# A change to a kernel

A Trainium2 kernel in raw Bass. Each change is traced through the code before it is run; then its result is given, and at the end why.

## The inputs

From the reference program:

~~~python
D_MODEL = 1024
BATCH = 1
SEQ = 512
DEPTH = 1
D_MIX = D_MODEL
CONV_CH = D_MIX // 2
CONV_WIDTH = 31
FOX_HEADS = 8
FOX_HEAD_DIM = 64
FOX_WIDTH = FOX_HEADS * FOX_HEAD_DIM
Q_BLOCK = 128
N_MEM = 256
MEM_HEADS = 4
MEM_HEAD_DIM = 128
MEM_INNER = MEM_HEADS * MEM_HEAD_DIM
D_FF = 4 * D_MODEL
EPS = 1e-6
NEG_INF = -1e30
IN_COLS = 2 * CONV_CH + 3 * FOX_WIDTH + FOX_HEADS
DEPTH_2 = 2
N_MIXERS = 2
N_MLA_LAYERS = (DEPTH_2 + 1) // N_MIXERS
N_HYENA_LAYERS = DEPTH_2 // N_MIXERS
MLA_HEADS = 8
QK_NOPE_DIM = 128
QK_ROPE_DIM = 64
V_HEAD_DIM = 128
Q_LORA_RANK = 384
KV_LORA_RANK = 256
MLA_IN_DIM = Q_LORA_RANK + KV_LORA_RANK + QK_ROPE_DIM
ROPE_THETA = 10000.0
HYENA_ORDER = 2
HYENA_EMB_DIM = 33
HYENA_FILTER_WIDTH = 64
HYENA_FAST_DECAY = 0.3
HYENA_SLOW_DECAY = 1.5
HYENA_TARGET = 1e-2
SHORT_CONV_WIDTH = 3
D_FF_2 = 2816
FFN_CONV_WIDTH = 3
NORM_EPS = 1e-5
RMS_EPS = 1e-6
DEEPNORM_ALPHA = (2.0 * DEPTH_2) ** 0.25
DEEPNORM_BETA = (8.0 * DEPTH_2) ** -0.25
def setup_inputs(seed=0):
    out = dict(first_inputs(seed))
    for name, value in second_inputs(seed + 1).items():
        if name != "x":
            out[name + "_2"] = value
    return out
def setup_inputs(seed=0):
    import zlib
    import numpy as np
    out = dict(_drawn_inputs(seed))
    spreads = {}
    factors = {'mla_g_q_2': 8.0,
     'mla_g_kv_2': 8.0,
     'hy_freq_2': 4.566,
     'hy_d_bias_2': 4.884,
     'ln1_b_2': 2.675}
    for name, (base, spread) in spreads.items():
        noise = np.random.default_rng([zlib.crc32(name.encode()), seed]).standard_normal(out[name].shape)
        drawn = base * np.exp(spread * noise) if base else spread * noise
        out[name] = __import__('jax').numpy.asarray(drawn.astype(out[name].dtype))
    for name, factor in factors.items():
        out[name] = (out[name] * factor).astype(out[name].dtype)
    return out
~~~

## The kernel

This version passes the check below. Parts that the changes do not touch are left out, as marked.

~~~python
from contextlib import ExitStack
import numpy as np
import concourse.bass as bass
from concourse import mybir
F = mybir.dt.float32
R = mybir.dt.float32r
I32 = mybir.dt.int32
ALU = mybir.AluOpType
ACT = mybir.ActivationFunctionType
AX = mybir.AxisListType.X
S = 512
D = 1024
# ... lines 13 to 77 left out
UNITS = [(sgn, o, c, rb) for o in range(2) for sgn in range(2) for c in range(2) for rb in range(2)]
class Quiet:
    def then_inc(self, sem, n):
        return self
QUIET = Quiet()
class Values:
# ... lines 84 to 87 left out
    def up(self, sem, *names, by=1):
        n = self.count[id(sem)] = self.count.get(id(sem), 0) + by
        for name in names:
            self.value[name] = (sem, n)
        return sem, by
    def now(self, sem):
        return sem, self.count.get(id(sem), 0)
    def at(self, *name):
        if not self.final:
            return None, 0
        return self.value[name]
class Lane:
    def __init__(self, eng):
        self.eng, self.passed = eng, {}
    def wait_ge(self, sem, value):
        if self.eng is None or self.passed.get(id(sem), 0) >= value:
            return
        self.eng.wait_ge(sem, value)
        self.passed[id(sem)] = value
    def mm(self, out, lhs, rhs, start, stop, shared=False):
        if self.eng is None:
            return QUIET
        if shared:
            return self.eng.matmul(out, lhs, rhs, start=start, stop=stop, skip_group_check=True)
        return self.eng.matmul(out, lhs, rhs, start=start, stop=stop)
    def mm3(self, out, lh, ll, rh, rl, start, stop, shared=False):
        self.mm(out, ll, rh, start, False, shared)
        self.mm(out, lh, rl, False, False, shared)
        return self.mm(out, lh, rh, False, stop, shared)
# ... lines 117 to 126 left out
    def copy(self, out, src, scale=1.0):
        return self.act(out, src, ACT.Copy, scale)
# ... lines 129 to 140 left out
    def low(self, out, src, high):
        return self.tt(out, src, high.bitcast(F), ALU.subtract)
# ... lines 143 to 158 left out
        self.n, self.order, self.slot, self.before = n, [], {}, {}
# ... lines 160 to 162 left out
        self.before[name] = self.order[k - self.n] if k >= self.n else None
# ... lines 164 to 208 left out
def build(nc, t):
    es = ExitStack()
    BASE = 16512
    def sb(name, kb, shape, dt=F):
        return nc.alloc_sbuf_tensor_at(name, shape, dt, offset=BASE + int(kb * 1024))
    def sem(name):
        return es.enter_context(nc.semaphore(name))
    with es:
        psum = [es.enter_context(nc.psum_tensor(f"ps{i}", [128, 512], F)) for i in range(8)]
        acc, act_tile, dve_tile, pool_tile = sem("acc"), sem("act_tile"), sem("dve_tile"), sem("pool_tile")
# ... lines 219 to 229 left out
        V = Values()
        up, at, now = V.up, V.at, V.now
# ... lines 232 to 239 left out
        IDT = sb("IDT", 75, [128, 128])
        ONE = sb("ONE", 75.5, [128, 128])
        IDR = sb("IDR", 76, [128, 128], R)
        MKR = sb("MKR", 76.5, [128, 128], R)
        SWAP = sb("SWAP", 76.5, [128, 128])
        SM = sb("SM", 77, [128, 256])
        TMP = [sb(f"TMP{i}", 78 + 2 * i, [128, 512]) for i in range(6)]
# ... lines 247 to 258 stand in the diff
        FH = sb("FH", A + 116.25, [128, 64], R)
        FL = sb("FL", A + 116.5, [128, 64], R)
        E0 = [TMP[4][0:1, :], TMP[5][0:1, :]]
        EB = sb("EB", 34, [16, 128])
        KD, XD = t["kd"], t["xd"]
        HH = sb("HH", A, [128, 8, 512], R)
        HL = sb("HL", A + 16, [128, 8, 512], R)
# ... lines 266 to 312 left out
        CQH = sb("CQH", A + 32, [128, 3, 512], R)
        CQL = sb("CQL", A + 38, [128, 3, 512], R)
        CVH = sb("CVH", A + 44, [128, 2, 512], R)
        CVL = sb("CVL", A + 48, [128, 2, 512], R)
# ... lines 317 to 349 left out
        def par(name, i=0, p=slice(0, 128)):
# ... lines 351 to 354 left out
        def bank(*group):
            return psum[bank_of[group]]
        def sums_of(nb, *group):
            return bank(*group)[:, 0:SUMW * nb:SUMW]
        def tmp(*name):
            return TMP[ring.slot[name]]
        def blk(i):
            return slice(128 * i, 128 * i + 128)
        def turning(o, j):
            return TMP[4 + j % 2] if o else tmp("zt", 0, j)
        def rows(o, m):
            return 2 + (CH["dft_z"][0] + m) % 2 if o and m < 2 else m % 2
        def half(c):
            return slice(512 * c, 512 * c + 512)
        def tokens(c):
            return slice(0, 512) if c is None else slice(256 * c, 256 * c + 256)
        def piece(c):
            return (0,) if c == 0 else ()
        def gated_here(o, m):
# ... lines 374 to 379 stand in the diff
            c = 128 if i == 1 else 0
            return bank("fs", h, max(i, 1))[:, c:c + 128 * (i + 1)]
        def turned(j):
            return slice((0, 512, 896)[j], (512, 896, 1280)[j])
        def tensor_program(pe):
            turn, held, tenant, begun = [0], set(), [None] * 8, set()
            def open_bank(*group, hold=False):
# ... lines 387 to 412 left out
            def column_sum(parts, nb=4, first=0):
                for group, ap, need, freed, done in parts:
                    ps = bank(*group) if group in begun else open_bank(*group, hold=True)
                    pe.wait_ge(*at(*need))
                    for b in range(nb):
                        ins = pe.mm(ps[:, SUMW * b:SUMW * b + SUMW], ap[:, blk(first + b)], ONE[:, 0:SUMW],
# ... lines 419 to 429 left out
            def spread(*group, slot, nb=4):
                ps = open_bank(*group)
                pe.wait_ge(*at("col", *group))
                for b in range(nb):
                    ins = pe.mm(ps[:, blk(b)], SM[:, slot + b:slot + b + 1].to_broadcast([128, 128]), IDT[:],
                                b == 0, b == nb - 1, shared=True)
                ins.then_inc(*up(acc, group))
            def keep_busy(products, n, *spent):
                wh, _ = place(n)
                pe.wait_ge(*at("w_high", n))
                for _ in range(products):
                    pe.mm(bank(*spent)[:], IDR[:], wh[:, 0:512], True, True, shared=True)
            def total(*group, ap, need, hold=False):
                ps = open_bank(*group, hold=hold)
                pe.wait_ge(*at(*need))
                pe.mm(ps[:], ONE[:], ap, True, True).then_inc(*up(acc, group))
            def gemm(group, chunks, KT, MT, operand, need, after=None, between=None, base=0, head=True, within=None,
                     halves=None, tail=None):
                def step(ps, m, k, wh, wl, h=None, *sub):
# ... lines 449 to 452 left out
                    return pe.mm3(ps[:, p], wh[:, col:col + 128], wl[:, col:col + 128], rh[:, p], rl[:, p],
# ... lines 454 to 509 left out
            for l in range(3):
                for c in range(2):
                    p = slice(256 * c, 256 * c + 256)
                    ps = open_bank("mlp", l, c)
                    pe.wait_ge(*at("f1"))
                    if l == 0:
                        pe.wait_ge(*at("zf"))
                        lhs, rhs = SM[0:33, 0:64], TMP[1][0:33, p]
                    else:
                        pe.wait_ge(*at("sin", l - 1, c))
                        lhs, rhs = SM[0:64, 64 * l:64 * l + 64], TMP[0 if l == 1 else 3][0:64, p]
                    pe.mm(ps[0:64, 0:256], lhs, rhs, True, True).then_inc(*up(acc, ("mlp", l, c)))
            def make_h(sgn, o, c, rb):
# ... lines 523 to 532 stand in the diff
                    for m in range(nm):
                        ps = open_bank("sp", o, kind, m, c)
                        for kt in range(2):
                            col = kt * 128 * nm + 128 * m + 1024 * part
                            q = 2 * (part ^ (m // 2)) + kt
                            pe.wait_ge(*at("hp", part, o, q, c))
                            ins = pe.mm3(ps[:], wh[:, col:col + 128], wl[:, col:col + 128], HPH[:, part, q, half(c)],
                                         HPL[:, part, q, half(c)], kt == 0, kt == 1)
                        last = [("w_used", n)] * (m == nm - 1 and c == 1 and o == 1 and kind != "c")
                        ins.then_inc(*up(acc, ("sp", o, kind, m, c), *last))
                        if between and m < 2:
                            between(c, m)
            for c in range(2):
                for rb in range(2):
                    make_h(0, 0, c, rb)
            spectrum(0, 0, "c", 0, 4, lambda c, rb: make_h(1, 0, c, rb))
            spectrum(1, 0, "x", 0, 1)
            spectrum(0, 0, "s", 1, 4, lambda c, rb: make_h(0, 1, c, rb))
            spectrum(0, 1, "c", 0, 4, lambda c, rb: make_h(1, 1, c, rb))
# ... lines 552 to 558 left out
            for k in range(8):
                pe.wait_ge(*at("hn", 0, k))
                ins = pe.mm3(ps[0:8, :], FH[:, 8 * k:8 * k + 8], FL[:, 8 * k:8 * k + 8], *feat(k), k == 0, k == 7)
# ... lines 562 to 564 left out
            def turn_f(n):
                if n == 0:
                    ps = open_bank("ft_")
                    pe.wait_ge(*at("fs_"))
                    for b in range(4):
                        ins = pe.turn(ps[:, 8 * b:8 * b + 8], FZ[:, blk(b)], IDT[0:8, 0:8])
# ... lines 571 to 581 left out
            for k in range(4):
                ins = pe.mm(ps[0:8, 128 * k:512], SM[:, 128 + 8 * k:136 + 8 * k], DG[:, 0:512 - 128 * k], k == 0, k == 3)
# ... lines 584 to 586 left out
            for c, n in enumerate(CH["win_v"]):
                wh, wl = chunk(n)
                for b in range(4):
                    for k in range(4):
                        kk = 4 * c + k
                        ins = pe.mm3(vb[b][:], HH[:, kk, blk(b)], HL[:, kk, blk(b)], wh[:, 512 * k:512 * k + 512],
# ... lines 593 to 598 left out
            def qk_tile(n):
# ... lines 600 to 603 left out
                for k in range(8):
                    col = (2 * k + n % 2) * 128
                    ins = pe.mm3(ps[:], wh[:, col:col + 128], wl[:, col:col + 128], *feat(k), k == 0, k == 7)
                ins.then_inc(*up(acc, ("qk", n), *[("w_used", CH["win_qk"][n // 2])] * (n % 2)))
            def fox_s(h):
                pb, j, ab, g = 64 * (h % 2), h // 2, 32 * (h % 4), h // 4
                hd = slice(pb, pb + 64)
                for i in (0, 2, 3):
                    open_bank("fs", h, max(i, 1))
                for i in range(4):
                    nk = 128 * (i + 1)
                    pe.mm(logits(h, i)[:, nk - 128:nk], IDR[:], MKR[:], i != 1, False, True)
                for q in range(4):
                    pe.wait_ge(*at("aug", q, g))
                for i in range(4):
                    pe.mm(logits(h, i), QA[ab:ab + 4, g, blk(i)], KA[ab:ab + 4, g, 0:128 * (i + 1)], False, False, True)
                pe.wait_ge(*at("q", j))
                pe.wait_ge(*at("k", j))
                for i in range(4):
                    nk = 128 * (i + 1)
                    ins = pe.mm3(logits(h, i), QH[hd, j, blk(i)], QL[hd, j, blk(i)], KH[hd, j, 0:nk], KL[hd, j, 0:nk],
# ... lines 625 to 637 left out
            def fox_pv(h):
                ps = open_bank("fo", h)
                for j in range(4):
                    q = slice(TOFS[j] + 128 * j, TOFS[j] + 512)
                    pe.wait_ge(*at("pt", h, min(j, 2)))
                    pe.wait_ge(*at("vv", j))
                    ins = pe.mm3(ps[:, 128 * j:512], VH[:, j, blk(h // 2)], VL[:, j, blk(h // 2)], PTH[:, q], PTL[:, q],
                                 j == 0, j == 3, shared=True)
                ins.then_inc(*up(acc, ("fo", h)))
            def mem_k(c, *tiles):
# ... lines 648 to 650 left out
                for k in range(8):
                    pe.wait_ge(*at("hm", k))
                    for m in tiles:
                        col = (2 * k + m) * 128
                        ins = pe.mm3(ps[m][:, 0:256], wh[:, col:col + 128], wl[:, col:col + 128], HMH[k],
# ... lines 656 to 686 left out
            def post(s, name):
                reserve("yp", s)
                close("yp", s)
                first = (("ys", s), DG, ("yacc", s, 5), None)
                last = (("ys", s), tmp(name, 7), ("ysq", s, 7), (name, 7))
                column_sum([(("ys", s), tmp(name, 6), ("ysq", s, 6), (name, 6), None),
                            (*(last if s == 3 else first), None), (*(first if s == 3 else last), ("ys", s))])
# ... lines 694 to 697 left out
            def mem_v(c, b):
                n = CH["w_mv"][c]
                wh, wl = chunk(n)
                for k in range(4):
                    kk = 4 * c + k
                    ins = pe.mm3(vb[b][:], HMH[kk][:, blk(b)], HML[:, kk, blk(b)], wh[:, 512 * k:512 * k + 512],
# ... lines 704 to 711 left out
            def mem_q(n):
# ... lines 713 to 715 left out
                for k in range(8):
                    col = (2 * k + n % 2) * 128
                    pe.wait_ge(*at("hn", 1, k))
                    ins = pe.mm3(ps[:], wh[:, col:col + 128], wl[:, col:col + 128], *feat(k), k == 0, k == 7)
                ins.then_inc(*up(acc, ("mq", n), *[("w_used", w)] * (n % 2)))
            def mem_s(h):
                for i in range(4):
# ... lines 723 to 727 left out
                    ins = pe.mm3(ps[:, c:c + 256], QMH[:, h, blk(i)], QML[:, h, blk(i)], KMH[:, h, :], KML[:, h, :],
# ... lines 729 to 805 left out
            def swap(*group, src, need):
# ... lines 807 to 809 left out
                pe.mm(ps[:], SWAP[:], src, True, True).then_inc(*up(acc, group))
# ... lines 811 to 856 left out
            def mla_s(h):
                p, hh = h // 2, h % 2
                for i in range(4):
# ... lines 860 to 862 left out
                    pe.mm3(ps[:], QNH[:, hh, blk(i)], QNL[:, hh, blk(i)], KNH[:, hh, :], KNL[:, hh, :], True, False)
                    pe.wait_ge(*at("qr", p, hh))
                    pe.wait_ge(*at("kr"))
                    pe.mm(ps[:], QR[hh][:, blk(i)], KRL[:], False, False)
                    pe.mm(ps[:], QR[hh][:, blk(i)], KRH[:], False, True).then_inc(*up(acc, ("ls", h, i)))
            def mla_t(h):
                for j in range(4):
                    ps = open_bank("lt", h, j)
                    for i in range(4):
                        pe.wait_ge(*at("lp", h, i))
                        ins = pe.turn(ps[:, blk(i)], PA[:, i, blk(j)], IDT[:])
                    ins.then_inc(*up(acc, ("lt", h, j)))
            def mla_pv(h):
                ps = open_bank("lo", h)
                for j in range(4):
                    pe.wait_ge(*at("lpt", h, j))
                    pe.wait_ge(*at("vl", h // 2, j // 2))
                    ins = pe.mm3(ps[:], V2H[:, j, blk(h % 2)], V2L[:, j, blk(h % 2)], PAH[:, j, :], PAL[:, j, :],
# ... lines 881 to 968 left out
            def turn_z(o, j):
                ps = open_bank("tz", o, j)
                pe.wait_ge(*at("zs", o, j))
                for tb in range(4):
                    ins = pe.turn(ps[:, blk(tb)], turning(o, j)[:, blk(tb)], IDT[:])
# ... lines 974 to 978 left out
            def to_spectrum(o, m, part, c):
# ... lines 980 to 983 left out
                for kt in range(2):
# ... lines 985 to 987 left out
                    ins = pe.mm3(ps[:], wh[:, col:col + 128], wl[:, col:col + 128],
                                 ZH[:, odd + kt, half(c)], ZL[:, odd + kt, half(c)], kt == 0, kt == 1)
                ins.then_inc(*up(acc, ("zf", o, m, part, c), *[("w_used", n)] * (o and m == 3 and part * c)))
            for o in range(2):
# ... lines 992 to 997 left out
                def istep(m, k):
# ... lines 999 to 1004 left out
                    return pe.mm3(pss[m][:, 256 * h:256 * h + 256], YH[o][k][:, blk(m)], YL[:, k, blk(m)],
# ... lines 1006 to 1033 left out
        def scalar_program(act):
            done = [0]
            def weights(n):
                while done[0] <= min(n, len(CHUNKS) - 1):
# ... lines 1038 to 1043 left out
                    act.copy(place(i)[0][:, 0:cols], W32[s][:, 0:cols]).then_inc(*up(w_high, ("w_high", i)))
            def out(*names):
                return up(act_tile, *names)
            def high(dst, src, name, scale=1.0):
                act.copy(dst, src, scale).then_inc(*out((*name, "hi")))
            act.wait_ge(*at("ones"))
            act.act(SM[64:128, 255:256], ONE[64:128, 0:1], ACT.Sin)
            def sine(l):
                for c in range(2):
                    a = TMP[3 if l == 1 else 0][0:64, 256 * c:256 * c + 256]
                    act.wait_ge(*at("arg", l, c))
                    act.act(a, a, ACT.Sin, -TURN).then_inc(*out(("sin", l, c)))
            def wp_high(sgn, o, c):
                q = 1024 * sgn + 512 * c
# ... lines 1058 to 1064 stand in the diff
                    if o == 1:
                        act.wait_ge(*at("sp", 0, "s" if sgn else "c", 3, c))
# ... lines 1067 to 1072 stand in the diff
            sine(2)
# ... lines 1074 to 1080 stand in the diff
            h_high(0, 0, 0, 0)
            weights(0)
            h_high(0, 0, 0, 1)
            act.wait_ge(*at("idt"))
            act.copy(IDR[:], IDT[:])
            act.wait_ge(*at("mk"))
            act.copy(MKR[:], TMP[5][:, 0:128]).then_inc(*out(("mkr",)))
# ... lines 1088 to 1090 left out
            high(FH[:], F32[:], ("wfh",))
            h_high(0, 0, 1, 1)
            turn = [0]
            def stage(o, kind, m, c):
# ... lines 1095 to 1101 left out
                act.copy(staged(k), bank("sp", o, kind, m, c)[:]).then_inc(
                    *out(("stage", k), ("free", "sp", o, kind, m, c)))
            def x_high(k):
# ... lines 1105 to 1107 left out
                act.act(HH[:, k, :], X[:, k, :], ACT.Identity, par("g_mix_pre", k)).then_inc(*out(("hn", 0, k, "hi")))
# ... lines 1109 to 1140 left out
            def scale_out(name):
# ... lines 1142 to 1144 left out
                act.copy(RS[:], bank("rs", name)[:]).then_inc(*out(("rscale", name), ("free", "rs", name)))
# ... lines 1146 to 1153 left out
            act.wait_ge(*now(act_tile))
            act.act(e1, e1, ACT.Exp, -1.0).then_inc(*out())
            act.wait_ge(*now(act_tile))
# ... lines 1157 to 1161 left out
            def products(first, last):
                for w in range(first, last + 1):
# ... lines 1164 to 1176 left out
            high(CHI[:], bank("cum")[0:8, :], ("cum_",))
            act.wait_ge(*now(act_tile))
            act.copy(NHI[:], CHI[:].bitcast(F), -1.0).then_inc(*out(("nhi",)))
            act.wait_ge(*at("cum_"))
            act.copy(NLO[:], CLO[:].bitcast(F), -1.0).then_inc(*out(("nlo",)))
# ... lines 1182 to 1191 left out
            for b in range(4):
                act.wait_ge(*at("v", b))
                act.wait_ge(*at("inv", "xs"))
                act.act(VH[:, b, :], bank("v", b)[:], ACT.Identity, SM[:, 4 + b:5 + b]).then_inc(*out(("vv", b, "hi")))
                products(9 + 2 * b, 10 + 2 * b)
            root(("ms",), 24, "eps6", 2)
            def qk_high(n):
# ... lines 1199 to 1205 left out
                high((KH if n % 2 else QH)[:, n // 2, :], tmp("qk", n)[:], ("k" if n % 2 else "q", n // 2))
# ... lines 1207 to 1231 left out
            def fox_turned(h):
                for j in range(3):
# ... lines 1234 to 1237 left out
                    high(PTH[:, q], bank("ft", h, j)[:, 0:q.stop - q.start], ("pt", h, j))
            def fox_high(h):
                hd = slice(64 * (h % 2), 64 * (h % 2) + 64)
                act.wait_ge(*at("fo", h))
                high(QH[hd, h // 2, :], bank("fo", h)[hd, :], ("cat", 4 + h // 2) if h % 2 else ("att", h))
            def mem_k_high(*tiles):
                for n in tiles:
                    act.wait_ge(*at("mk", n))
                    high(KMH[:, n, :], bank("mk", n)[:, 0:256], ("km", n))
            def memory_high(first, last):
                for k in range(first, last + 1):
                    act.wait_ge(*at("mnt", k))
                    high(HMH[k], tmp("mn", k)[:, 0:256], ("hm", k))
            def silu(j):
# ... lines 1252 to 1254 left out
                act.wait_ge(*now(act_tile))
                high(HH[:, j, :], CO[:, j, :], ("cat", j))
# ... lines 1257 to 1264 left out
            for h in range(8):
# ... lines 1266 to 1279 left out
                if h == 0:
                    act.wait_ge(*at("mr"))
                    act.copy(MRS[:], bank("mr")[:, 0:256]).then_inc(*out(("mrs",), ("free", "mr")))
# ... lines 1283 to 1292 left out
            def y_out(s, name, Y, group, n, *need):
# ... lines 1294 to 1296 left out
                act.copy(Y[:, n, :], bank(group, n)[:]).then_inc(*out(("y", s, n)))
# ... lines 1298 to 1300 left out
            def post(s, Y, g2, *need):
                for k in range(8):
# ... lines 1303 to 1309 left out
                    elif k:
                        act.act(HH[:, k, :], X[:, k, :], ACT.Identity, par(g2, k)).then_inc(*out(("hn", s, k, "hi")))
# ... lines 1312 to 1417 left out
            act.wait_ge(*now(act_tile))
# ... lines 1419 to 1423 left out
            for c, n in enumerate(CH["mla_in"]):
                weights(n + 1)
                for m in (2 * c, 2 * c + 1):
                    i = m - 1
                    act.wait_ge(*at("mi", m))
                    if m:
                        for k in range(8):
                            act.wait_ge(*at("xr", 3, k))
                        act.copy(CQF[:, i, :], bank("mi", m)[:]).then_inc(*out(("cqf", i)))
# ... lines 1433 to 1435 left out
                    else:
                        act.wait_ge(*at("angle"))
                        act.copy(KRS[:], bank("mi", 0)[:]).then_inc(*out(("krs",)))
# ... lines 1439 to 1449 left out
            def query(p):
# ... lines 1451 to 1453 left out
                act.copy(QRS[:], bank("uq", p, 2)[:]).then_inc(*out(("qrs", p)))
# ... lines 1455 to 1532 left out
            def deep_norm(d):
# ... lines 1534 to 1539 left out
                for c in range(2):
                    p = tokens(c)
                    for k in range(1 - c, 8):
                        act.wait_ge(*at("xn", d, k, *piece(c)))
                        act.act(HH[:, k, p], X[:, k, p], ACT.Identity, 1.0, par(b, k)).then_inc(
                            *out(("hn", 4 + d, k, "hi", *piece(c))))
# ... lines 1546 to 1554 left out
            def deep_norm_whole(d, split):
                g, b = ("ln2_g0", "ln2_b0") if d == 1 else ("ln2_g1", "ln2_b1")
                deep_root(d, None)
                if not split:
                    act.wait_ge(*at("mu", d, None))
                    act.copy(RS[:], bank("mu", d, None)[:]).then_inc(*out(("mus",)))
                    act.wait_ge(*at("rstd", d, None))
                    act.copy(DG[:], bank("rstd", d, None)[:]).then_inc(*out(("rstds",)))
                for k in range(8):
# ... lines 1564 to 1568 left out
                    act.act(X[:, k, :], X[:, k, :], ACT.Identity, par(g, k), par(b, k)).then_inc(
                        *out(("x1", d, k), ("hn", 4 + d, k, "hi")))
            def ffn(l):
                for c, n in enumerate(CH[f"up2_{l}"]):
                    weights(n + 1)
                    for i in (2 * c, 2 * c + 1):
# ... lines 1575 to 1579 left out
                        act.copy(PADB[i % 4][:, 1:513], bank(("fu", l), i)[:]).then_inc(
# ... lines 1581 to 1606 left out
            def z_high(o, j):
# ... lines 1608 to 1611 left out
                high(ZH[:, :, blk(j)], p3, ("zh", o, j))
            for c, n in enumerate(CH["hy_in"]):
                weights(n + 1)
                for i in (2 * c, 2 * c + 1):
                    act.wait_ge(*at("hy", i))
                    act.wait_ge(*at(*(("hyu", i - 2) if i >= 2 else ("hpads",))))
                    act.copy(PADH[i % 2][:, 1:513], bank("hy", i)[:]).then_inc(*out(("hpad", i), ("free", "hy", i)))
                    if 11 <= i < 19:
                        z_high(0, i - 11)
            def y_high(o, k):
# ... lines 1622 to 1629 left out
                high(YH[o][k][:], YF[:, k, :], ("yh", o, k))
            def hy_high(k):
                act.wait_ge(*at("z2", 1, k))
                act.wait_ge(*at("zf", 1, 3, 1, 1))
                act.copy(HYH[:, k, 0:256], VG[0][:, k, 0:256]).then_inc(*out(("hz", k, "hi1")))
                act.copy(HYH[:, k, 256:512], VG[0][:, k, 511:255:-1]).then_inc(*out(("hz", k, "hi2")))
# ... lines 1636 to 1657 left out
        def vector_program(dve):
            taps = [0]
            def out(*names):
                return up(dve_tile, *names)
# ... lines 1662 to 1671 left out
            def low(dst, src, hi, name, *names):
                dve.wait_ge(*at(*name, "hi"))
                dve.low(dst, src, hi).then_inc(*out(name, *names))
# ... lines 1675 to 1683 left out
            def reduce_angle(arg, P, *names):
                kq = TMP[4][0:P, :]
                dve.wait_ge(*now(dve_tile))
                dve.ts(kq, arg, 1.0 / TWO_PI, MAGIC, ALU.mult, ALU.add).then_inc(*out())
                dve.wait_ge(*now(dve_tile))
                dve.ts(kq, kq, MAGIC, None, ALU.subtract).then_inc(*out())
                for c in (C1, C2, C3):
                    dve.wait_ge(*now(dve_tile))
                    dve.stt(arg, kq, -c, arg, ALU.mult, ALU.add).then_inc(*out())
                dve.wait_ge(*now(dve_tile))
                dve.ts(arg, arg, PI_IN, -PI_IN, ALU.min, ALU.max).then_inc(*out(*names))
            def layer(l):
                for c in range(2):
                    p = slice(256 * c, 256 * c + 256)
                    arg, kq = bank("mlp", l, c)[0:64, 0:256], TMP[4][0:64, p]
                    dve.wait_ge(*now(dve_tile))
                    dve.wait_ge(*at("mlp", l, c))
                    dve.ts(arg, arg, SM[0:64, 192 + l:193 + l], SM[0:64, 196:197], ALU.add, ALU.mult).then_inc(*out())
                    dve.wait_ge(*now(dve_tile))
                    dve.ts(kq, arg, MAGIC, None, ALU.add).then_inc(*out())
                    dve.wait_ge(*now(dve_tile))
                    dve.stt(TMP[3 if l == 1 else 0][0:64, p], kq, MAGIC, arg, ALU.subtract, ALU.subtract).then_inc(
                        *out(("arg", l, c), ("free", "mlp", l, c)))
            def keep_first(n):
                sgn, o, c, rb = UNITS[n]
                if sgn or rb:
# ... lines 1710 to 1712 left out
                if o:
                    dve.wait_ge(*at(f"e00{c}"))
                dve.wait_ge(*at("h", 0, o, 0, c))
                dve.cast(E0[c], bank("h", 0, o, 0, c)[0:1, :]).then_inc(*out(("first", o, c)))
            def h_decay(n):
                sgn, o, c, rb = UNITS[n]
                dve.wait_ge(*at("h", sgn, o, rb, c))
                dve.wait_ge(*at("dec"))
                if n == 0:
                    dve.wait_ge(*at("fh3", 1))
                dve.tt(TMP[n % 2][:], bank("h", sgn, o, rb, c)[:], DEC[:, rb, half(c)], ALU.mult).then_inc(*out())
            def h_mirror(n):
                sgn, o, c, rb = UNITS[n]
                b = bank("h", sgn, o, 2 + rb, c)
                dve.wait_ge(*at("h", sgn, o, 2 + rb, c))
                dve.tt(b[:], b[:], DEC[:, 2 + rb, half(c)], ALU.mult).then_inc(*out(("hd", n)))
            def h_sum(n):
                sgn, o, c, rb = UNITS[n]
                dve.wait_ge(*at("hd", n))
                dve.tt(bank("h", sgn, o, rb, c)[:], TMP[n % 2][:], bank("h", sgn, o, 2 + rb, c)[:], ALU.add).then_inc(
                    *out(("ht", sgn, o, rb, c)))
            def h_difference(n):
                sgn, o, c, rb = UNITS[n]
                b = bank("h", sgn, o, 2 + rb, c)
                dve.tt(b[:], TMP[n % 2][:], b[:], ALU.subtract).then_inc(
                    *out(("ht", sgn, o, 2 + rb, c), *[("tf", "fa", n % 2)] * (n >= 14)))
            def h_low(n, d):
                sgn, o, c, rb = UNITS[n]
                q = 2 * d + rb
                low(HPL[:, sgn, q, half(c)], bank("h", sgn, o, q, c)[:], HPH[:, sgn, q, half(c)],
                    ("hp", sgn, o, q, c), ("free", "h", sgn, o, q, c))
            for l in range(3):
# ... lines 1745 to 1757 stand in the diff
                    h_mirror(n)
                    h_sum(n)
                    h_difference(n)
# ... lines 1761 to 1766 stand in the diff
            inverse(("xcol",), 0, [("inv", "xs"), ("col", "rs", 0)])
            for k in range(24, 36):
                dve.wait_ge(*at("kd", k))
            dve.wait_ge(*at("sp", 1, "s", 3, 1))
            dve.fill(U[:, :, 0:30], 0.0).then_inc(*out(("u0",)))
            bf = PAR[:, POFF["b_forget"]:POFF["b_forget"] + 8]
            dve.wait_ge(*at("f"))
# ... lines 1774 to 1785 left out
            dve.wait_ge(*now(dve_tile))
# ... lines 1787 to 1835 left out
            for b in range(4):
                dve.wait_ge(*at("vv", b, "hi"))
# ... lines 1838 to 1855 left out
            def maximum(group, nk, scale, slot):
# ... lines 1857 to 1860 left out
                dve.wait_ge(*now(dve_tile))
# ... lines 1862 to 1875 left out
            def fox_low(h):
                hd = slice(64 * (h % 2), 64 * (h % 2) + 64)
                low(QL[hd, h // 2, :], bank("fo", h)[hd, :], QH[hd, h // 2, :],
                    ("cat", 4 + h // 2) if h % 2 else ("att", h), ("free", "fo", h))
            def scaled_memory(first, last):
                for k in range(first, last + 1):
# ... lines 1882 to 1931 left out
            def post(s, Y, g, g2):
                inverse(("ys", s), 8, [("col", "rps", s)])
                dve.wait_ge(*at("free", *earlier["yp", s]))
                for k in range(10):
# ... lines 1936 to 1947 left out
                    if k == 0:
                        dve.wait_ge(*at("xr", s, 0))
                        if g2 is None:
                            dve.cast(HH[:, 0, :], X[:, 0, :]).then_inc(*out(("hn", s, 0, "hi")))
                        else:
                            dve.ts(HH[:, 0, :], X[:, 0, :], par(g2), None, ALU.mult).then_inc(*out(("hn", s, 0, "hi")))
                    if k == 0 or k > 2:
                        j = max(k - 2, 0)
                        dve.wait_ge(*at("hn", s, j, "hi"))
# ... lines 1957 to 1961 left out
            def residual_whole(s, Y, g):
                inverse(("ys", s), 8, [("col", "rps", s)])
                dve.wait_ge(*at("free", *earlier["yp", s]))
                for k in range(8):
# ... lines 1966 to 1974 left out
                    if k == 0:
                        dve.wait_ge(*at("xr", s, 0))
                        dve.cast(HH[:, 0, :], X[:, 0, :]).then_inc(*out(("hn", s, 0, "hi")))
                    if k in (0, 2):
                        j = k // 2
                        dve.wait_ge(*at("hn", s, j, "hi"))
                        dve.low(HL[:, j, :], X[:, j, :], HH[:, j, :]).then_inc(*out(("hn", s, j)))
            def add_squares(s, Y, start=1, end=7):
                for k in range(start, end + 1):
                    dve.wait_ge(*at("hsq", s, k))
                    if k > 1:
                        dve.wait_ge(*now(dve_tile))
# ... lines 1987 to 2058 left out
            for n in range(32):
# ... lines 2060 to 2064 left out
                dve.wait_ge(*now(dve_tile))
# ... lines 2066 to 2076 left out
            dve.wait_ge(*now(dve_tile))
# ... lines 2078 to 2090 left out
            def low_part(name, k, ready):
                hi, lo = (CQH, CQL) if name == "nq" else (CVH, CVL)
# ... lines 2093 to 2100 left out
            def rope(plain, copied, swapped, dst, name):
# ... lines 2102 to 2107 left out
                dve.wait_ge(*now(dve_tile))
# ... lines 2109 to 2188 left out
            def moments(d, c):
# ... lines 2190 to 2194 left out
                dve.wait_ge(*now(dve_tile))
                dve.tt(sq, mu, mu, ALU.mult).then_inc(*out())
                dve.wait_ge(*now(dve_tile))
# ... lines 2198 to 2204 left out
            def deep_norm(d, group):
# ... lines 2206 to 2217 left out
                def hn_low(k, c):
                    p = tokens(c)
                    dve.wait_ge(*at("hn", 4 + d, k, "hi", *piece(c)))
# ... lines 2221 to 2231 left out
                for c in range(2):
# ... lines 2233 to 2235 left out
                    for k in range(9):
                        if k < 8:
                            scaled(k, c)
                        if c == 0 and k == 0:
                            dve.wait_ge(*at("xn", d, 0, 0))
                            dve.ts(HH[:, 0, 0:256], X[:, 0, 0:256], par(b), None, ALU.add).then_inc(
                                *out(("hn", 4 + d, 0, "hi", 0)))
# ... lines 2243 to 2254 left out
            def deep_norm_whole(d, split):
# ... lines 2256 to 2267 left out
                for k in range(9):
# ... lines 2269 to 2273 left out
                    if split and k == 0:
                        dve.wait_ge(*at("xn", d, 0))
                        dve.ts(HH[:, 0, :], X[:, 0, :], par(g), par(b), ALU.mult, ALU.add).then_inc(
                            *out(("hn", 4 + d, 0, "hi")))
# ... lines 2278 to 2285 left out
            def ffn(l):
                for n in range(44):
# ... lines 2288 to 2293 left out
                    dve.wait_ge(*now(dve_tile))
                    dve.stt(o, q[:, 1:513], par(cw, 3 * j + 1), o, ALU.mult, ALU.add).then_inc(*out())
                    dve.wait_ge(*now(dve_tile))
# ... lines 2297 to 2313 left out
            def z_low(o, j):
                p3 = bank("tz", o, j)[:].rearrange("p (a c) -> p a c", a=4)
                low(ZL[:, :, blk(j)], p3, ZH[:, :, blk(j)], ("zh", o, j), ("free", "tz", o, j))
            for n in range(24):
# ... lines 2318 to 2321 left out
                dve.wait_ge(*now(dve_tile))
                dve.stt(y[:], q[:, 1:513], par("w_short", 3 * n + 1), y[:], ALU.mult, ALU.add).then_inc(*out())
                dve.wait_ge(*now(dve_tile))
# ... lines 2325 to 2337 left out
            def products(o, m, c):
                kb = KB[rows(o, m)]
                kr, ki = kb[:, half(c)], kb[:, 1024 + 512 * c:1536 + 512 * c]
                kr2 = kr if m else KX[o][:, half(c)]
# ... lines 2342 to 2357 left out
            def inverse_low(k):
                n = CH["dft_i"][0]
                p = slice(1024 + 128 * (k - 1), 1280 + 128 * (k - 1))
# ... lines 2361 to 2363 left out
            for o in range(2):
# ... lines 2365 to 2377 left out
                for m in range(8):
# ... lines 2379 to 2388 left out
                    dve.wait_ge(*now(dve_tile))
                    dve.tt(v1, v1, ps[:, 256:512], ALU.add).then_inc(*out())
                    dve.tt(v2, v2, ps[:, 256:512], ALU.subtract).then_inc(*out(("zv", o, m), ("free", "zi", o, m)))
                    if gated_here(o, m):
                        dve.wait_ge(*now(dve_tile))
# ... lines 2394 to 2410 left out
        def pool_program(pool):
            done = [0]
            def weights(n):
                while done[0] <= min(n, len(CHUNKS) - 1):
# ... lines 2415 to 2421 left out
                    for q in range(0, cols, step):
                        p = slice(q, q + step)
                        ins = pool.low(place(i)[1][:, p], W32[s][:, p], place(i)[0][:, p])
                    ins.then_inc(*up(w_low, ("w_low", i)))
            def out(*names):
                return up(pool_tile, *names)
            def wp(sgn, o, c):
                c0 = 2048 * o + 512 * c
                pool.wait_ge(*at("fw"))
                if o:
                    pool.wait_ge(*at("fh3", 1))
                    pool.wait_ge(*at("wp", 1 - sgn, sgn, c))
                if (sgn, o, c) == (1, 0, 1):
                    pool.wait_ge(*at("mlp", 2, 1))
                pool.tt(filter_sum(sgn, o, c), FW[:, c0:c0 + 512], FW[:, c0 + 1024:c0 + 1536],
                        ALU.subtract if sgn else ALU.add).then_inc(*out(("wpt", sgn, o, c)))
# ... lines 2438 to 2444 stand in the diff
            wp_low(0, 0, 0)
            wp(1, 0, 0)
            wp_low(0, 0, 1)
# ... lines 2448 to 2462 stand in the diff
                    if k > 1:
                        pool.wait_ge(*at(*name, k - 1))
                    pool.wait_ge(*at(*need, 0))
                    pool.wait_ge(*at(*need, k))
                    names = [("tf", *freed, i) for i in ((0, 1) if k == 1 else (k,))] if freed else []
                    pool.tt(dst, tile(0) if k == 1 else dst, tile(k), ALU.add).then_inc(*out((*name, k), *names))
            add_up(DG[:], lambda k: tmp("xs", k)[:], 7, ("xsq",), ("xacc",), ("xs",))
# ... lines 2470 to 2481 left out
            def taps(first, last):
                for w in range(first, last + 1):
# ... lines 2484 to 2508 left out
            for k in range(8):
                pool.wait_ge(*at("hm", k, "hi"))
# ... lines 2511 to 2531 left out
            for k in range(2, 8):
                pool.wait_ge(*at("hn", 3, k, "hi"))
# ... lines 2534 to 2546 left out
            def deep_norm_whole(d, ahead):
                weights(ahead)
                for k in (1, 3, 4, 6):
                    pool.wait_ge(*at("hn", 4 + d, k, "hi"))
# ... lines 2551 to 2592 left out
            for o in range(2):
                for m, c in GROUPS[o]:
# ... lines 2595 to 2600 left out
                    pool.tt(YF[:, 2 * m, half(c)], q[0], q[1], ALU.subtract).then_inc(
                        *out(("yf", o, 2 * m, c), ("tf", "q", o, m, c, 0), ("tf", "q", o, m, c, 1)))
                    pool.wait_ge(*at("yi", o, m, c))
                    pool.tt(YF[:, 2 * m + 1, half(c)], q[2], q[3], ALU.add).then_inc(
# ... lines 2605 to 2633 left out
        def sync_program(sp):
# ... lines 2635 to 2646 left out
            def store_kd(o, row, nm):
                for c in range(2):
                    for m in range(nm):
# ... lines 2650 to 2652 left out
                        sp.dma(KD[o, row + 2 * m, :, half(c)], staged(k)).then_inc(
                            *up(kd_stored[k % 4 if k < 28 else k - 24], ("kd", k), by=16))
            def store_first(o):
                for c in range(2):
                    sp.wait_ge(*at("first", o, c))
# ... lines 2658 to 2739 left out
            first = CH["hy_in"][0]
# ... lines 2741 to 2830 left out
        up = v["ffn_w_up_2"][l]
# ... lines 2832 to 2920 left out
~~~

## The check

Each version is built for the chip and then run in the instruction-level simulator with its race detector on. The run must end, and the outputs must be finite and agree with the reference within bounds. A version can fail by a data race, a semaphore race, a deadlock, NaN or inf, wrong values, a read of memory that it has not written, or a refusal by the build. The simulator fills memory that was never written with NaN and refuses most reads of bytes that still belong to an earlier tile.

## Change 1, to the kernel above

~~~diff
--- before.py
+++ after.py
@@ -247,12 +247,12 @@
         RS, DG = TMP[4], TMP[5]
         A = 90
         FW = sb("FW", A, [64, 4096])
-        WPH = sb("WPH", A + 16, [64, 2048], R)
-        WPL = sb("WPL", A + 24, [64, 2048], R)
+        WP = sb("WP", A + 16, [128, 2048], R)
+        HS = [sb(f"HS{i}", A + 24 + 2 * i, [128, 512]) for i in range(4)]
         HPH = sb("HPH", A + 32, [128, 2, 4, 1024], R)
         HPL = sb("HPL", A + 64, [128, 2, 4, 1024], R)
         DEC = sb("DEC", A + 96, [128, 4, 1024])
-        H3H = sb("H3H", A + 112, [64, 512], R)
+        H3 = sb("H3", A + 112, [128, 512], R)
         H3L = sb("H3L", A + 114, [64, 512], R)
         STG = [sb(f"STG{k}", 32 + 2 * k if k < 4 else A + 88 + 2 * k, [128, 512])[:] for k in range(12)]
         F32 = sb("F32", A + 116, [128, 64])
@@ -374,6 +374,8 @@
             return o == 1 or m % 2 == 0
         def filter_sum(sgn, o, c):
             return TMP[2 + c][0:64, :] if o or sgn else STG[c][0:64, :]
+        def low_on_pool(n):
+            return n > 3
         def staged(k):
             return STG[k % 4 if k < 28 else k - 24]
         def logits(h, i):
@@ -523,10 +525,12 @@
                 for q in (rb, 2 + rb):
                     ps = open_bank("h", sgn, o, q, c)
                     pe.wait_ge(*at("fh3", q // 2))
+                    w = 1024 * sgn + 512 * c
+                    pe.mm(ps[:], H3L[:, blk(q)], WP[0:64, w:w + 512], True, False)
+                    pe.wait_ge(*at("fh3", q // 2, "twin"))
                     pe.wait_ge(*at("wp", sgn, o, c))
-                    w = 1024 * sgn + 512 * c
-                    pe.mm3(ps[:], H3H[:, blk(q)], H3L[:, blk(q)], WPH[:, w:w + 512], WPL[:, w:w + 512],
-                           True, True).then_inc(*up(acc, ("h", sgn, o, q, c)))
+                    pe.mm(ps[:], H3[:, blk(q)], WP[:, w:w + 512], False, True).then_inc(
+                        *up(acc, ("h", sgn, o, q, c)))
             def spectrum(n, o, kind, part, nm, between=None):
                 wh, wl = chunk(n)
                 for c in range(2):
@@ -1058,7 +1062,7 @@
                 act.wait_ge(*at("wpt", sgn, o, c))
                 if o == 1:
                     act.wait_ge(*at("h", sgn, 0, 3, 1))
-                high(WPH[:, q:q + 512], filter_sum(sgn, o, c), ("wp", sgn, o, c))
+                high(WP[0:64, q:q + 512], filter_sum(sgn, o, c), ("wp", sgn, o, c))
             def h_high(sgn, o, c, rb):
                 for q in (rb, 2 + rb):
                     act.wait_ge(*at("ht", sgn, o, q, c))
@@ -1067,6 +1071,13 @@
                         if sgn == 0:
                             act.wait_ge(*at("sp", 0, "x", 0, c))
                     high(HPH[:, sgn, q, half(c)], bank("h", sgn, o, q, c)[:], ("hp", sgn, o, q, c))
+                n = UNITS.index((sgn, o, c, rb))
+                if low_on_pool(n):
+                    if low_on_pool(n - 4):
+                        p, r, d, b = UNITS[n - 4]
+                        act.wait_ge(*at("hp", p, r, 2 + b, d))
+                    act.copy(HS[n % 4][:], bank("h", sgn, o, 2 + rb, c)[:]).then_inc(
+                        *out(("hc", n), ("free", "h", sgn, o, 2 + rb, c)))
             sine(0)
             sine(1)
             wp_high(0, 0, 0)
@@ -1074,7 +1085,10 @@
             for c in range(2):
                 p = slice(256 * c, 256 * c + 256)
                 act.wait_ge(*at("sin", 2, c))
-                high(H3H[:, p], TMP[0][0:64, p], ("fh3", c))
+                high(H3[0:64, p], TMP[0][0:64, p], ("fh3", c))
+            for c in range(2):
+                p = slice(256 * c, 256 * c + 256)
+                act.copy(H3[64:128, p], TMP[0][0:64, p]).then_inc(*out(("fh3", c, "twin")))
             wp_high(0, 0, 1)
             wp_high(1, 0, 0)
             wp_high(1, 0, 1)
@@ -1745,13 +1759,13 @@
                 layer(l)
             for c in range(2):
                 p = slice(256 * c, 256 * c + 256)
-                low(H3L[:, p], TMP[0][0:64, p], H3H[:, p], ("fh3", c))
+                low(H3L[:, p], TMP[0][0:64, p], H3[0:64, p], ("fh3", c))
             for n in range(17):
                 if n:
                     h_low(n - 1, 0)
                 if n < 16:
                     h_decay(n)
-                if n:
+                if n and not low_on_pool(n - 1):
                     h_low(n - 1, 1)
                 if n < 16:
                     keep_first(n)
@@ -1761,6 +1775,8 @@
             dve.wait_ge(*at("par"))
             for k in range(8):
                 dve.wait_ge(*at("hn", 0, k, "hi"))
+                if k > 3:
+                    dve.wait_ge(*at("hp", 1, 1, 3, 1))
                 dve.stt(HL[:, k, :], X[:, k, :], par("g_mix_pre", k), HH[:, k, :].bitcast(F), ALU.mult,
                         ALU.subtract).then_inc(*out(("hn", 0, k)))
             weights(2)
@@ -2438,7 +2454,9 @@
             def wp_low(sgn, o, c):
                 q = 1024 * sgn + 512 * c
                 pool.wait_ge(*at("wp", sgn, o, c, "hi"))
-                pool.low(WPL[:, q:q + 512], filter_sum(sgn, o, c), WPH[:, q:q + 512]).then_inc(
+                if o:
+                    pool.wait_ge(*now(pool_tile))
+                pool.low(WP[64:128, q:q + 512], filter_sum(sgn, o, c), WP[0:64, q:q + 512]).then_inc(
                     *out(("wp", sgn, o, c), *[("tf", "fw", c)] * (sgn and o)))
             wp(0, 0, 0)
             wp(0, 0, 1)
@@ -2448,15 +2466,32 @@
             wp(1, 0, 1)
             wp_low(1, 0, 0)
             wp_low(1, 0, 1)
+            pool.wait_ge(*now(pool_tile))
             weights(0)
             weights(1)
             pool.wait_ge(*at("wfh", "hi"))
             pool.low(FL[:], F32[:], FH[:]).then_inc(*out(("wf_",)))
-            for sgn in range(2):
-                for c in range(2):
-                    wp(sgn, 1, c)
-                for c in range(2):
-                    wp_low(sgn, 1, c)
+            def h_low(first, last):
+                for n in range(first, last + 1):
+                    sgn, o, c, rb = UNITS[n]
+                    q = 2 + rb
+                    pool.wait_ge(*at("hc", n))
+                    pool.wait_ge(*at("hp", sgn, o, q, c, "hi"))
+                    pool.low(HPL[:, sgn, q, half(c)], HS[n % 4][:], HPH[:, sgn, q, half(c)]).then_inc(
+                        *out(("hp", sgn, o, q, c)))
+            wp(0, 1, 0)
+            wp(0, 1, 1)
+            h_low(4, 7)
+            wp_low(0, 1, 0)
+            wp_low(0, 1, 1)
+            pool.wait_ge(*now(pool_tile))
+            wp(1, 1, 0)
+            wp(1, 1, 1)
+            h_low(8, 11)
+            wp_low(1, 1, 0)
+            wp_low(1, 1, 1)
+            pool.wait_ge(*now(pool_tile))
+            h_low(12, 15)
             pool.wait_ge(*at("e011"))
             def add_up(dst, tile, n, need, name, freed=None, start=1):
                 for k in range(start, n + 1):
~~~

### Trace

1. Hunks in order.
- Allocation: WPH and WPL (64 partitions each) become one `WP` [128, 2048] at A+16; `HS0..3` [128, 512] fp32 fill A+24 to A+32; `H3H` becomes `H3` [128, 512] at A+112.
- `low_on_pool(n)` is true for n > 3.
- `make_h`: three matmuls become two; waits on `fh3`, new `fh3 twin`, `wp`; the `wp` wait moves below the first matmul.
- `wp_high` writes `WP[0:64]`.
- `h_high` copies bank ("h", sgn, o, 2+rb, c) into `HS[n % 4]`, raises `hc` and the bank's `free`.
- ScalarE writes `H3[0:64]` and a twin in `H3[64:128]`.
- VectorE `low` reads `H3[0:64]`; `h_low(n-1, 1)` is skipped for units above 3.
- VectorE waits for ("hp", 1, 1, 3, 1) before `HL[:, k]` with k > 3.
- `wp_low` writes `WP[64:128]`, with a self wait for o = 1.
- GpSimd gains `h_low` and a new order of the o = 1 work.

2. Space. WP takes 2048 × 4 = 8 KiB, A+16 to A+24. HS3 starts at A+30 and ends at A+32, where HPH begins. H3 takes 2 KiB, A+112 to A+114, where H3L begins. No new overlap arises among these names.

3. Arithmetic. Matmul one gives H3L·WPhigh over 64 rows. Matmul two contracts 128 rows: H3high·WPhigh on rows 0:64 plus twin·WPlow on rows 64:128. These are the three terms of `mm3`. Flags run start=True, then start=False with stop=True, so the accumulation group is well formed.

4. What orders the first matmul after the write of `WP[0:64]`? It is `pe.mm(ps[:], H3L[:, blk(q)], WP[0:64, w:w + 512], True, False)`. Before it stand only `open_bank(...)` and the wait on ("fh3", q // 2). The writer is ScalarE's `high(WP[0:64, q:q + 512], ...)`, which raises ("wp", sgn, o, c, "hi"). The wait on ("wp", sgn, o, c), which implies that name through `wp_low`, now comes after this read. Any order must come through another chain, unit by unit.

5. Unit 0, (0,0,0,0), w = 0. ScalarE order: `sine(0)`, `sine(1)`, `wp_high(0,0,0)`, `sine(2)`, H3 high c=0, c=1, twins, `wp_high(0,0,1)`, `wp_high(1,0,0)`, `wp_high(1,0,1)`, `h_high(0,0,0,0)`. VectorE's ("fh3", 0) waited on ("fh3", 0, "hi"), a count on `act_tile` above that of `wp_high(0,0,0)`. That count covers the write, so unit 0 is safe. Unit 1 reads the same columns after TensorE passed ("wp",0,0,0).

6. Unit 2, (0,0,1,0), w = 512, reads `WP[0:64, 512:1024]`, written by `wp_high(0,0,1)`. TensorE has so far passed: ("fh3", 0/1), the twins, ("wp",0,0,0). The twin counts lie below `wp_high(0,0,1)` on `act_tile`. ("wp",0,0,0) comes from `wp_low(0,0,0)`, which waited only on ("wp",0,0,0,"hi"); GpSimd's wait on ("wp",0,0,1,"hi") stands in the later `wp_low(0,0,1)`. None of these reaches the writer.

7. Does `open_bank` supply the order? Its body is left out. Banks opened so far: six ("mlp", l, c), four for units 0 and 1, so unit 2 opens the 11th and 12th. With eight banks taken in turn, as `turn` and `tenant` suggest, the earlier tenants are ("mlp",1,0) and ("mlp",1,1), freed by VectorE's `layer(1)` long before. Unit 3 would likewise follow ("mlp",2,c). A free of an "h" bank would cover the write, since `h_low` waits on an `h_high` count, but the first such reuse is the 15th opening, in `spectrum`. On the printed lines the read in unit 2 and ScalarE's write are unordered: a read-after-write race on `WP[0:64, 512:1024]`.

8. Which symptom? Those bytes have no printed writer before `wp_high(0,0,1)`. If TensorE arrives first, the read meets unwritten memory. TensorE must first finish unit 0's second matmuls, which wait for the twin c=1, the instruction directly before `wp_high(0,0,1)`, whose input ("wpt",0,0,1) has long been ready. Seven matmuls of 512 columns then separate TensorE from unit 2, against one ScalarE copy of 512 elements. The write most likely lands first, leaving an unordered pair with correct data.

9. Later units. Unit 4, (1,0,0,0), runs inside `spectrum` after the wait on ("hp", part, o, q, c), which implies `h_high(0,0,0,0)` and so all four `wp_high` calls before it. For o = 1 the place of `wp_high(sgn,1,c)` in ScalarE's order is left out; the same gap could recur for unit 8, where the stale value would be the o = 0 filter.

10. Operand partitions. `pool.low(WP[64:128,...], filter_sum, WP[0:64,...])` reads partitions 0:64 and writes 64:128 on GpSimd. The Trainium skill, "GPSIMD Engine Reference", states that for elementwise work each core serves its own 16 partitions, which makes this shift doubtful; whether the build refuses it the Trainium skill does not say. Both inputs start at partition 0, so the two input starts agree. ScalarE's `act.copy(H3[64:128, p], TMP[0][0:64, p])` also shifts by 64, a quadrant start. A refusal stays possible and is not shown by a printed line.

11. The twin read of TMP[0]. It follows ScalarE's waits on ("sin",2,c). `h_decay(0)` overwrites TMP[0] after ("h",0,0,0,0), whose matmul waited only on twin c=0. Twin c=1 reads `TMP[0][0:64, 256:512]`, which `h_decay(0)` also writes (`TMP[n % 2][:]`). Its other wait, ("fh3", 1), implies only ("fh3",1,"hi"), two counts below twin c=1. ("wp",0,0,0) implies a still earlier count. So a write-after-read pair on TMP[0] is unordered unless ("dec") covers it, and that producer is left out. This second race lies near unit 0, even before step 7's.

12. HS ring. Unit 4 writes HS0 with no ring wait (n−4 = 0); those bytes are new. Unit 8 waits on ("hp",1,0,2,0), GpSimd's read of HS0 for unit 4; unit 15 waits on unit 11's. GpSimd reads after ("hc", n). The ring is closed. The bank ("h", ..., 2+rb, c) is read only by ScalarE after ("ht", ...), and its `free` rides on the last copy.

13. HL spans A+16 to A+32; k = 4..7 covers the HS bytes, and the wait on ("hp",1,1,3,1) is unit 15's GpSimd read, the last. That closes the reuse.

14. Deadlock? `h_low(4,7)` needs ScalarE's `h_high` for sign 1, o = 0. `wp_low(0,1,c)` needs `wp_high(0,1,c)`, which needs ("wpt",0,1,c), raised earlier. `wp(1,1,c)` waits on ("wp",0,1,c), raised just before. No cycle appears in the printed lines.

15. Weighing. A build refusal (step 10) would come first but is not established. Two unordered pairs follow from printed lines: TMP[0] (step 11) and `WP[0:64, 512:1024]` in unit 2 (step 7), the latter resting on turn-wise bank reuse. Timing favours written data, so the forecast is a data race rather than an unwritten read.

Verdict before the run: it fails with a data race (chance of passing: 10 in 100).

### Result

The version failed with a data race.

~~~text
RaceCondition: Single-core race (core 0)
READ(WP_86) without proper synchronization with prior op WRITE(WP_86) which is Activation instruction #13, but this READ is only synchronized with Activation instructions through #12.
Prior Instruction I-1817 : ACT Activation wait:S[pool_tile]>=2 out=[dt.float32r@WP_86_set+512:[[2048, 64], [1, 512]]] in=[dt.float32@STG1_97_set:[[512, 64], [1, 512]], 0, 1, 0] func=ActivationFunctionType.Copy  update:S[act_tile]++1
Current Instruction I-7134 :  PE Matmult out=[dt.float32@ps2_set:[[512, 128], [1, 512]]] in=[dt.float32r@WP_86_set+512:[[2048, 64], [1, 512]], dt.float32r@H3L_95_set:[[512, 64], [1, 128]]] start_tensor_calc=True stop_tensor_calc=False tile_size=(64, 128) tile_position=(0, 0) 
~~~

## Trying a fix

Step 7 found this. The PE read of WP_86+512 into ps2 is unit 2's first matmul; Activation #13, the write from STG1, is `wp_high(0, 0, 1)`. PE is synchronized only through #12. It needs the "hi" wait. Step 11's unordered twin read of `TMP[0]` needs one too.

~~~diff
--- before.py
+++ after.py
@@ -527,4 +527,5 @@
                     pe.wait_ge(*at("fh3", q // 2))
                     w = 1024 * sgn + 512 * c
+                    pe.wait_ge(*at("wp", sgn, o, c, "hi"))
                     pe.mm(ps[:], H3L[:, blk(q)], WP[0:64, w:w + 512], True, False)
                     pe.wait_ge(*at("fh3", q // 2, "twin"))
@@ -1735,4 +1736,5 @@
                 if n == 0:
                     dve.wait_ge(*at("fh3", 1))
+                    dve.wait_ge(*at("fh3", 1, "twin"))
                 dve.tt(TMP[n % 2][:], bank("h", sgn, o, rb, c)[:], DEC[:, rb, half(c)], ALU.mult).then_inc(*out())
             def h_mirror(n):
~~~

The "hi" wait puts every first matmul after the ScalarE write it reads, in both orders of filters, while the low half is still awaited later. The twin wait puts `h_decay(0)` after ScalarE's last read of `TMP[0]`. Neither awaited instruction depends on its waiter, so no cycle appears, and no count or space changes. The remaining risk is a hidden fault in the `HS` ring, the GpSimd partition shift or left-out ScalarE order; a pass is likely. Chance of passing: 80 in 100.

The patched version passed the check.

The run confirms that the patched version passes the check; it was not run on a chip. The "hi" wait cures the reported fault. It gives up only a start of the first matmul before the high half is written; the wait on the low half stays below it. The text before the patch calls the `TMP[0]` pair unordered, but that rests on the left-out producer of ("dec"). No run had the "hi" wait without the twin wait, so the need for the twin wait is not proven.

## Why change 1 failed

The rule comes from the message: a read must be synchronized with the prior write of the same bytes. Before the change, the wait on ("wp", sgn, o, c) stood above all of `mm3`, and through `wp_low` it implied the "hi" count. The Trainium skill, "Trainium Architecture — The Big Picture", states that engines synchronize only through semaphores, so on a chip the matmul could read these columns before they are written.

The trace in hindsight. Steps 6 and 7 decided it; `ps2` fits the 11th opening (10 mod 8 = 2), though `open_bank` is left out.

Step 8, "Seven matmuls of 512 columns then separate": twin c = 1 is first awaited at unit 0, q = 2; one matmul there and four in unit 1 make five.

Step 11, "two counts below twin c=1" is right (twins c = 0, c = 1 follow), but its race rests on the left-out ("dec") producer, and no run reported it. Step 15 is therefore wrong to say that this pair follows from printed lines. The patched version orders the pair with a new wait.

Step 10 assumed a fixed 16-partition map; the cores count from the operand's start partition. Both shifted writes built and remain in the patched version, which settles the refusal, not chip behaviour.

To carry over. When a semaphore wait moves below an instruction, check each operand of that instruction against its own writer in every pass of the loop. Where another engine is the writer, the waits still above the instruction, directly or through what other engines waited for, must reach the writer's count.
